# A change to a kernel

A Trainium2 kernel in raw Bass. Each change is traced through the code before it is run; then its result is given, and at the end why.

## The inputs

From the reference program:

~~~python
D_MODEL = 1024
BATCH = 1
SEQ = 256
DEPTH = 1
HEAD_DIM = 64
SWA_HEADS = 8
SWA_KV_HEADS = 2
SWA_GROUP = SWA_HEADS // SWA_KV_HEADS
WINDOW = 128
DIFF_HEADS = 4
DIFF_VDIM = 2 * HEAD_DIM
BLOCK = 128
D_FF = 2816
CONV_WIDTH = 3
RMS_EPS = 1e-6
NEG_INF = -1e30
SWA_Q = SWA_HEADS * HEAD_DIM
SWA_KV = SWA_KV_HEADS * HEAD_DIM
DIFF_QK = DIFF_HEADS * 2 * HEAD_DIM
DIFF_V = DIFF_HEADS * DIFF_VDIM
IN_COLS = SWA_Q + 2 * SWA_KV + 2 * DIFF_QK + DIFF_V + 2 * D_MODEL
MEM_LEN = 256
CONV_CH = 512
CONV_GROUPS = 8
MOBA_HEADS = 8
MOBA_HEAD_DIM = 64
MOBA_WIDTH = MOBA_HEADS * MOBA_HEAD_DIM
MOBA_BLOCK = 256
MOBA_TOPK = 3
MOBA_QCHUNK = 16
MEM_HEADS = 4
MEM_HEAD_DIM = 128
MEM_WIDTH = MEM_HEADS * MEM_HEAD_DIM
N_BRANCH = 3
IN_SPLITS = [CONV_CH, CONV_CH, CONV_CH, MOBA_WIDTH, MOBA_WIDTH, MOBA_WIDTH, MEM_WIDTH,
             D_MODEL, D_MODEL, D_MODEL]
IN_COLS_2 = sum(IN_SPLITS)
FFN_CONV_WIDTH = 3
EPS = 1e-6
_drawn_inputs = setup_inputs
def setup_inputs(seed=0):
    out = dict(first_inputs(seed))
    for name, value in second_inputs(seed + 1).items():
        if name != "x":
            out[name + "_2"] = value
    return out
def setup_inputs(seed=0):
    import zlib
    import numpy as np
    out = dict(_drawn_inputs(seed))
    spreads = {}
    factors = {'norm1_g': 8.0,
     'swa_sinks': 10.855,
     'diff_lambda': 2.778,
     'diff_subln_g': 8.0,
     'norm2_g': 6.901,
     'conv_b': 8.0,
     'g_mix_2': 3.044,
     'b_gate_2': 8.0,
     'conv_b_2': 24.376,
     'moba_q_gain_2': 32.643,
     'moba_k_gain_2': 31.266,
     'g_mem_2': 8.0,
     'memq_gain_2': 8.0,
     'memk_gain_2': 8.0,
     'g_ffn_2': 15.069,
     'ffn_conv_b_2': 21.249}
    for name, (base, spread) in spreads.items():
        noise = np.random.default_rng([zlib.crc32(name.encode()), seed]).standard_normal(out[name].shape)
        drawn = base * np.exp(spread * noise) if base else spread * noise
        out[name] = __import__('jax').numpy.asarray(drawn.astype(out[name].dtype))
    for name, factor in factors.items():
        out[name] = (out[name] * factor).astype(out[name].dtype)
    return out
~~~

## The kernel

This version passes the check below. Parts that the changes do not touch are left out, as marked.

~~~python
from contextlib import ExitStack
import numpy as np
import concourse.bass as bass
from concourse import mybir
ALU = mybir.AluOpType
ACT = mybir.ActivationFunctionType
F32 = mybir.dt.float32
F32R = mybir.dt.float32r
I32 = mybir.dt.int32
AX_X = mybir.AxisListType.X
P = 128
D = 1024
KT = D // P
S = 256
NT = S // P
UNIT = 2048
RAW, SPLIT = 4, 4
AHEAD = SPLIT - 1
F = 2816
FJ = F // 256
# ... lines 21 to 23 left out
LAM_INIT = 0.8 - 0.6
# ... lines 25 to 42 left out
    after = {WIN1 + at: (a,) for a, at in
             enumerate((3, 5, 7, 9, 11, 13, 14, 15, 16, 17, 18, 20, 24, 25, 27, 28), 8)}
# ... lines 45 to 49 left out
FIRST = 3
MEMKV, WIN1, BR1, WO1, FFN1 = 0, 4, 21, 25, 29
# ... lines 52 to 67 left out
ITEMS1 = {4: ("swa", 0), 5: ("swa", 1), 6: ("swa", 2), 7: ("swa", 3),
          8: ("diff", 0), 9: ("diff", 1), 10: ("diff", 2), 11: ("diff", 3)}
ITEMS2 = {11: ("moba", 0), 13: ("moba", 1), 15: ("moba", 2), 17: ("moba", 3), 19: ("mem", 0), 21: ("mem", 1)}
ITEM_NO = {("swa", i): i for i in range(4)}
ITEM_NO.update({("diff", i): 4 + i for i in range(4)})
ITEM_NO.update({("moba", i): 8 + i for i in range(4)})
ITEM_NO.update({("mem", i): 12 + i for i in range(2)})
# ... lines 75 to 82 stand in the diff
for _name, (_tiles, _heads, _, _) in NORMS.items():
# ... lines 84 to 89 stand in the diff
        if first <= w < first + n:
            b = 2 * ((w - first + 1) % 4)
            return (b, b + 1)
    for first, b in ((WO1, 4), (WO2, 6)):
        if first <= w < first + 4:
            return ((b + w - first) % 8,)
    return (w % 3 if w >= WIN2 else (w - WIN1) % 3,)
def build_evacuations():
    counts, done, last_in, before = {"act": 0, "dve": 0, "x1": 0, "x5": 0}, {}, {}, {}
# ... lines 99 to 106 left out
        before[w] = {last_in[b] for b in unit_banks(w) if b in last_in}
# ... lines 108 to 115 left out
MADE_IDENT, MADE_EPS, MADE_MATRICES, MADE_DIST, MADE_ALL = 2, 3, 8, 10, 17
def two_blocks(nc, t, out):
    ctx = ExitStack()
    with ctx:
        base = [(nc.sbuf_base + 63) // 64 * 64]
        def place(name, shape, dt, at=None):
# ... lines 122 to 130 left out
        hhi, _ = place("hhi", [P, KT, S], F32R)
        hlo, _ = place("hlo", [P, KT, S], F32R)
# ... lines 133 to 146 left out
        ident, _ = place("ident", [P, P], F32)
# ... lines 148 to 150 left out
        small, _ = place("small", [P, 256], F32)
        std, _ = place("std", [P, N_STAT], F32)
        rstd, _ = place("rstd", [P, N_STAT], F32)
# ... lines 154 to 168 left out
        sq_lo, _ = place("sq_lo", [P, KT, S], F32, at=scratch_at)
        sq_mid, _ = place("sq_mid", [P, KT, S], F32, at=scratch_at + 8 * S * 4)
# ... lines 171 to 177 left out
        ps = ctx.enter_context(nc.psum_tensor("ps", [P, 8, 512], F32))
        def f32(ap):
            return ap.bitcast(F32)
        mg = proj
        mem, mhi, mlo = proj, yhi, ylo
# ... lines 183 to 189 left out
        std_mix, r_sq, mix_mean = small[:, 158:160], small[:, 160:162], small[:, 162:164]
        sinks = small[:, 104:112]
        nmax, rsum, rinv = small[:, 112:116], small[:, 116:120], small[:, 120:124]
        neglam = small[:, 124:125]
        lam_d, lam_e, lam_s = small[:, 126:128], small[:, 128:130], small[:, 130:131]
        gdiff, gmoba, gmem = small[:, 131:132], small[:, 132:133], small[:, 133:134]
        eps = small[:, 134:135]
        eps_root = small[:, 140:141]
# ... lines 198 to 202 left out
        def sem(name):
            if name not in sems:
                sems[name] = ctx.enter_context(nc.semaphore(name))
            return sems[name]
        landed = [sem(f"raw_landed{i}") for i in range(RAW)]
        raw_done = sem("raw_done")
        hi_ready = sem("hi_ready")
        gemm_done = sem("gemm_done")
        emptied = {"act": sem("emptied_by_act"), "dve": sem("emptied_by_dve"),
                   "x1": sem("x1_ready"), "x5": sem("x5_ready")}
# ... lines 213 to 223 left out
        FF = [FFN1, FFN2]
        @block.sync
        def _(sp):
            def load(r, src, it=0):
                if r >= RAW:
                    sp.wait_ge(raw_done, it * BODY + (r - RAW + 1))
# ... lines 230 to 239 stand in the diff
                    sp.wait_ge(sem("hlo_ready"), KT)
                    sp.dma_start(memt[:, :, :], t["mem_rows"].rearrange("(a p) b -> p a b", p=P))\
# ... lines 242 to 256 left out
            for u in range(4):
                sp.wait_ge(sem("x6_ready"), u + 1)
# ... lines 259 to 261 left out
        def _(pool):
# ... lines 263 to 266 left out
                ins.then_inc(sem("const_made"), 1)
                pool.wait_ge(sem("const_made"), n)
            step(nc.gpsimd.memset(ident[:, :], 0.0))
            step(nc.gpsimd.affine_select(out=ident[:, :], in_=ident[:, :], compare_op=ALU.not_equal, fill=1.0,
                                         base=0, pattern=[[-1, P]], channel_multiplier=1))
# ... lines 272 to 303 left out
        def _(act):
# ... lines 305 to 309 left out
            def copy(dst, src, func=ACT.Copy, **kw):
                return nc.scalar.activation(dst, src, func, **kw)
            def round_unit(w, it=0):
                if w >= NW:
                    return
                r = RAW_OF[("w", w)]
                act.wait_ge(landed[r % RAW], it * (16 * BODY // RAW) + 16 * (r // RAW + 1))
                if w >= SPLIT:
                    act.wait_ge(gemm_done, it * BODY + (w - SPLIT + 1))
                copy(whi[:, w % SPLIT, :], raw[:, r % RAW, :]).then_inc(hi_ready, 1)
            def square(src, dst, i, ready=None):
                if ready is not None:
                    act.wait_ge(ready, i + 1)
                copy(dst[:, 2 * i:2 * i + 2, :], src[:, 2 * i:2 * i + 2, :], ACT.Square).then_inc(sem("sq_ready"), 1)
            def square_all(src, dst, ready=None):
                for i in range(4):
                    square(src, dst, i, ready)
            def root(name, preload=False, tokens=None):
                if preload:
                    copy(eps_root, eps, ACT.Sqrt)
                (c, n), (_, heads, bank, _) = STAT[name], NORMS[name]
                at = SUMMED.get(name, 0)
                act.wait_ge(sem(f"{name}_mean"), 1)
                if tokens is not None:
                    act.wait_ge(sem("eps_mem_made" if name == "memk" else "eps_mix_made"), 1)
                if tokens is None:
                    copy(std[:, c:c + n], ps[:, bank, at:at + n], ACT.Sqrt, bias=eps).then_inc(sem(f"{name}_std"), 1)
                    return
                def of(columns, tt):
                    return columns.rearrange("p (c t h) -> p t c h", t=NT, h=heads)[:, tt]
                for tt in range(NT):
                    copy(of(std[:, c:c + n], tt), of(ps[:, bank, 0:n], tt), ACT.Sqrt, bias=tokens[:, tt:tt + 1])\
                        .then_inc(sem(f"{name}_std"), 1)
# ... lines 343 to 353 left out
            def empty(w, dst, src, func=ACT.Copy, **kw):
                act.wait_ge(gemm_done, w + 1)
                copy(dst, src, func, **kw).then_inc(emptied["act"], 1)
            def pair(bank):
                return bank.rearrange("p (a b) -> p a b", a=2)
            def first_tile(i):
                act.wait_ge(sem("first_gain"), i + 1)
                if i == 0:
                    act.wait_ge(sem("x_turned"), 1)
                src = ps[:, TURN_BANK + i // 2, S * (i % 2):S * (i % 2) + S]
                copy(hhi[:, i, :], src, ACT.Identity, scale=gs1[:, i:i + 1], bias=mod[:, i:i + 1])
                copy(tmp[:, i, :], src, ACT.Identity, scale=gs1[:, i:i + 1], bias=mod[:, i:i + 1])\
                    .then_inc(sem("hhi_ready"), 1)
            def memory_tile(i):
                copy(mhi[:, i, :], mem[:, i, :], ACT.Identity, scale=col("g_mem_2", i)).then_inc(sem("mhi_ready"), 1)
            def memory_keys(i):
                empty(MEMKV + i, kmem[:, 2 * i:2 * i + 2, :], pair(ps[:, unit_banks(MEMKV + i)[0], :]))
            def memory_values(i):
                w = MEMKV + 2 + i
                empty(w, vmem[:, :, 256 * i:256 * i + 256], pair(ps[:, unit_banks(w)[0], :]))
# ... lines 374 to 382 stand in the diff
            copy(csig[:, :], cs[:, :], ACT.Sigmoid).then_inc(sem("csig_ready"), 1)
            act.wait_ge(sem("xt_landed"), 16)
# ... lines 385 to 416 stand in the diff
                n = ITEM_NO[item]
                act.wait_ge(sem("max_ready"), n + 1)
                for m in range(2):
                    for q, (a, b) in enumerate(item_spans(kind)):
                        src = ps[:, SCORE_BANK + m, a - 1:b - 1] if kind == "mem" else probs[:, m, a:b]
                        c = 2 * m + q
                        k = STAT["qm"][0] + 4 * i + c
# ... lines 424 to 451 left out
            for s in range(18):
                if s >= 1:
# ... lines 454 to 457 left out
                    elif kind == "kava":
                        act.wait_ge(gemm_done, w + 1)
# ... lines 460 to 469 left out
                    elif kind == "vd":
                        c = 256 * (k - 7)
# ... lines 472 to 479 stand in the diff
                    for tt in range(NT):
                        copy(memt[:, tt, :], memt[:, tt, :], ACT.Square, scale=D ** -0.5,
                             accum_out=mem_sq[:, tt:tt + 1]).then_inc(sem("mem_mean"), 1)
                if s == 14:
                    act.wait_ge(sem("mem_mean"), NT)
                    c = STAT["mem"][0]
                    copy(std[:, c:c + NT], mem_sq, ACT.Sqrt, bias=eps).then_inc(sem("mem_std"), 1)
                    root("diff")
                if s == 16:
                    act.wait_ge(sem("mem_rstd"), 1)
                    for tt in range(NT):
                        c = STAT["mem"][0] + tt
                        act.wait_ge(emptied["act"], EVACUATED[MEMKV + 3][1])
                        copy(vmem[:, tt, :], vmem[:, tt, :], scale=rstd[:, c:c + 1]).then_inc(sem("vmem_scaled"), 1)
                if s == 15:
                    for i in range(2):
# ... lines 496 to 501 stand in the diff
                        round_merged(k, 0)
                    if u < 2 * nbr - 1:
                        round_unit(b0 + u + AHEAD)
# ... lines 505 to 524 stand in the diff
                w0 = FF[f]
                func = (ACT.Gelu, ACT.Silu)[f]
                def pad_a(c, j, b, it=0):
                    if f:
                        return
                    act.wait_ge(gemm_done, it * BODY + (w0 + c + 1))
# ... lines 531 to 540 left out
                def round_product(j, b, it=0):
                    act.wait_ge(sem(f"glu_done{f}"), it * STEPS + (j + 1))
                    if j >= 2:
# ... lines 544 to 550 stand in the diff
                    if kind == "g":
                        pad_a(c - 1, j, j % 2, it)
                    if kind == "d" and j + 1 < FJ or kind == "a" and c == 2:
# ... lines 554 to 559 stand in the diff
                    for c, (kind, j) in enumerate(FFN_BODY):
                        slot(len(FFN_HEAD) + c, kind, j, it)
                for c, (kind, j) in enumerate(FFN_TAIL):
                    slot(3 * FJ - len(FFN_TAIL) + c, kind, j)
# ... lines 564 to 566 left out
            for s in range(27):
                if s == 2:
                    root("memk", tokens=eps_mem)
                if s >= 1:
                    w, k = WIN2 + s - 1, s - 1
                    kind, bank = IN2[k][0], ps[:, unit_banks(w)[0], :]
                    if kind in ("q", "k"):
                        act.wait_ge(gemm_done, w + 1)
                        copy(tmp[:, 2 * k:2 * k + 2, :], pair(bank), ACT.Square).then_inc(sem("qk_sq"), 1)
                        empty(w, proj[:, 2 * k:2 * k + 2, :], pair(bank))
                    elif kind == "v":
                        act.wait_ge(gemm_done, w + 1)
# ... lines 579 to 584 left out
                    elif kind == "qm":
                        c = 2 * (k - 6)
                        act.wait_ge(gemm_done, w + 1)
                        copy(conv_t[:, c:c + 2, :], pair(bank), ACT.Square).then_inc(sem("qm_sq"), 1)
# ... lines 589 to 592 left out
                    elif kind == "g":
                        act.wait_ge(gemm_done, w + 1)
# ... lines 595 to 615 stand in the diff
                if s == 9:
                    root("qm", tokens=eps_mix)
                if s in (14, 15):
                    i = s - 14
# ... lines 620 to 626 stand in the diff
            V = nc.vector
            link_n = 0
            def link(ins):
                nonlocal link_n
                link_n += 1
                ins.then_inc(sem("dve_step"), 1)
                dve.wait_ge(sem("dve_step"), link_n)
            def pair(bank):
                return bank.rearrange("p (a b) -> p a b", a=2)
            def fold_ada(a):
                r, m, q = RAW_OF[("ada", a)], a // 4, a % 4
                columns = (a, 8 + a) if a < 8 else (8 * m + 2 * q, 8 * m + 2 * q + 1)
                dve.wait_ge(landed[r % RAW], 16 * (r // RAW + 1))
# ... lines 640 to 644 left out
            def split_low(w, it=0, fold=True):
                if w >= NW:
                    return
                r = RAW_OF[("w", w)]
                dve.wait_ge(hi_ready, it * BODY + (w + 1))
                if w >= SPLIT:
                    dve.wait_ge(gemm_done, it * BODY + (w - SPLIT + 1))
                V.tensor_tensor(wlo[:, w % SPLIT, :], raw[:, r % RAW, :], f32(whi[:, w % SPLIT, :]),
                                ALU.subtract).then_inc(raw_done, 1)
                if fold:
                    fold_after(w)
# ... lines 656 to 659 left out
                    r += 1
            def gains(dst, m, name):
# ... lines 662 to 673 stand in the diff
            def invert(name, halves=1):
                c, n = STAT[name]
                dve.wait_ge(sem(f"{name}_std"), halves)
                V.reciprocal(rstd[:, c:c + n], std[:, c:c + n]).then_inc(sem(f"{name}_rstd"), 1)
            def spread(name, i=0):
                dve.wait_ge(sem(f"{name}_spread"), 1)
                _, heads, _, bank = NORMS[name]
# ... lines 681 to 703 left out
            def first_gain(i):
                fold_ada(i)
                dve.wait_ge(raw_done, RAW_OF["ada", i] + 1)
                V.scalar_tensor_tensor(out=gs1[:, i:i + 1], in0=mod[:, 8 + i:9 + i], scalar=1.0, in1=col("norm1_g", i),
                                       op0=ALU.add, op1=ALU.mult).then_inc(sem("first_gain"), 1)
            def first_low(i):
                dve.wait_ge(sem("hhi_ready"), i + 1)
                V.tensor_tensor(hlo[:, i, :], tmp[:, i, :], f32(hhi[:, i, :]), ALU.subtract).then_inc(sem("hlo_ready"), 1)
            def memory_low(i):
                dve.wait_ge(sem("mhi_ready"), i + 1)
                V.scalar_tensor_tensor(out=mlo[:, i, :], in0=mem[:, i, :], scalar=col("g_mem_2", i), in1=f32(mhi[:, i, :]),
                                       op0=ALU.mult, op1=ALU.subtract).then_inc(sem("mlo_ready"), 1)
            dve.wait_ge(sem("vec_landed"), 16)
            V.tensor_scalar(gdiff, col("diff_subln_g"), 1.0 - LAM_INIT, None, ALU.mult)
            V.tensor_scalar(gmoba, col("moba_q_gain_2"), col("moba_k_gain_2"), HD ** -0.5, ALU.mult, ALU.mult)
# ... lines 719 to 726 stand in the diff
            dve.wait_ge(sem("csig_ready"), 1)
            link(V.tensor_tensor(cs[:, :], cs[:, :], csig[:, :], ALU.mult))
            dve.wait_ge(sem("lam_landed"), 16)
            for i in range(2):
                V.tensor_tensor_reduce(out=lam_in[:, 2 * i, :], in0=lam_in[:, 2 * i, :], in1=lam_in[:, 2 * i + 1, :],
                                       scale=1.0, scalar=0.0, op0=ALU.mult, op1=ALU.add,
                                       accum_out=lam_d[:, i:i + 1]).then_inc(sem("lam_dots"), 1)
            dve.wait_ge(sem("const_made"), MADE_DIST)
# ... lines 735 to 747 left out
            split_low(WIN1 + 1, fold=False)
            first_gain(4)
            first_low(3)
            split_low(WIN1 + 2, fold=False)
            for i in (5, 6, 7):
# ... lines 753 to 761 stand in the diff
                if kind == "mem":
                    dve.wait_ge(sem("scores_done"), n + 1)
                else:
# ... lines 765 to 773 left out
                    if n == 0:
                        dve.wait_ge(sem("const_made"), MADE_ALL)
# ... lines 776 to 788 left out
                for q, (a, b) in enumerate(item_spans(kind)):
                    src = ps[:, SCORE_BANK:SCORE_BANK + 2, a - 1:b - 1] if kind == "mem" else probs[:, :, a:b]
# ... lines 791 to 832 left out
            def attention(items, s, w):
                if s - 1 in items:
                    empty_pt(items[s - 1])
                if s in items:
                    scores(items[s])
                    split_low(w, fold=False)
                    normalise(items[s])
                    fold_after(w)
            for s in range(18):
                if s not in ITEMS1:
                    split_low(WIN1 + s + AHEAD)
# ... lines 844 to 849 stand in the diff
                    invert("diff")
                if s == 15:
# ... lines 852 to 856 left out
                if s == 16:
                    for i in range(2):
                        dve.wait_ge(sem("ydhi_ready"), i + 1)
                        c = slice(4 + 2 * i, 6 + 2 * i)
                        V.tensor_tensor(ylo[:, c, :], proj[:, QD + 2 * i:QD + 2 * i + 2, :], f32(yhi[:, c, :]),
                                        ALU.subtract).then_inc(sem("ydlo_ready"), 1)
            def merge(w, b, nbr, k, by_bank=False):
                r, half = b % nbr, b // nbr
                dve.wait_ge(sem("first_bank_done") if by_bank else gemm_done, k + 1 if by_bank else w + 1)
                for i, bank in enumerate(unit_banks(w)):
                    if by_bank and i == 1:
                        dve.wait_ge(gemm_done, w + 1)
# ... lines 869 to 890 left out
            def low_merged(k, half):
                for i in range(2):
                    dve.wait_ge(sem("mghi_ready"), 4 * k + 2 * half + i + 1)
                    c = slice(4 * half + 2 * i, 4 * half + 2 * i + 2)
                    V.scalar_tensor_tensor(out=hlo[:, c, :], in0=mg[:, c, :], scalar=0.5, in1=f32(hhi[:, c, :]),
                                           op0=ALU.mult, op1=ALU.subtract).then_inc(sem("mglo_ready"), 1)
            def merge_all(b0, nbr, o0, k):
                for u in range(1, 2 * nbr):
# ... lines 899 to 901 left out
                    if u < 2 * nbr - 1:
                        split_low(b0 + u + AHEAD)
                merge(b0 + 2 * nbr - 1, 2 * nbr - 1, nbr, k, by_bank=True)
                low_merged(k, 1)
                split_low(o0 + AHEAD - 1)
                split_low(o0 + AHEAD)
            merge_all(BR1, 2, WO1, 0)
            dve.wait_ge(sem("x_landed"), 16)
# ... lines 910 to 929 stand in the diff
                w0 = FF[f]
                table = col(("conv_w", "ffn_conv_w_2")[f], n=88).rearrange("p (a b) -> p a b", b=22)
# ... lines 932 to 934 left out
                def convolve(j, b, it=0):
# ... lines 936 to 939 left out
                    if f:
                        if j < 2:
                            dve.wait_ge(sem("spread_r_ready"), 1)
                        dve.wait_ge(gemm_done, it * BODY + (w0 + (3 * j - 1 if j else 0) + 1))
# ... lines 944 to 948 left out
                    for tap in range(3):
                        for c in range(2):
                            dst = fc[:, b, S * c:S * c + S]
                            src = fa[:, b, c, tap:tap + S]
                            if tap == 0:
                                V.tensor_scalar(dst, src, cw[:, b, 0, c:c + 1], cw[:, b, 3, c:c + 1],
                                                ALU.mult, ALU.add).then_inc(conv_step, 1)
# ... lines 956 to 962 left out
                def gate_it(c, j, b, it=0):
                    dve.wait_ge(sem(f"act_done{f}"), it * STEPS + (j + 1))
                    dve.wait_ge(gemm_done, it * BODY + (w0 + c + 1))
# ... lines 966 to 968 left out
                        .then_inc(sem(f"glu_done{f}"), 1)
                    dve.wait_ge(sem(f"fhi_ready{f}"), it * STEPS + (j + 1))
# ... lines 971 to 982 stand in the diff
                    for c, (kind, j) in enumerate(FFN_BODY):
                        slot(len(FFN_HEAD) + c, kind, j, it)
                for c, (kind, j) in enumerate(FFN_TAIL):
                    slot(3 * FJ - len(FFN_TAIL) + c, kind, j)
            def w_down_summed(f, u):
                if u < 3:
                    dve.wait_ge(sem(f"bank_summed{f}"), u + 1)
                else:
                    dve.wait_ge(gemm_done, FF[f] + 3 * FJ)
# ... lines 992 to 1004 left out
            def mix_norm():
                c = STAT["final"][0]
                r = rstd[:, c:c + NT]
                invert("final")
                dve.wait_ge(sem("final_rstd"), 1)
                link(V.tensor_tensor(r_sq, r, r, ALU.mult))
                V.tensor_tensor(mix_mean, r_sq, ps[:, NORMS["mix"][2], SUMMED["mix"]:SUMMED["mix"] + NT], ALU.mult)\
                    .then_inc(sem("mix_scaled"), 1)
                dve.wait_ge(sem("mix_std"), 1)
                m = STAT["mix"][0]
                link(V.tensor_tensor(std_mix, std[:, c:c + NT], std[:, m:m + NT], ALU.mult))
                V.reciprocal(rstd[:, m:m + NT], std_mix).then_inc(sem("mix_rstd"), 1)
# ... lines 1017 to 1024 stand in the diff
                    for i in range(2):
                        r = spread("memk", i)
# ... lines 1027 to 1039 stand in the diff
                    norm_h(2, lambda c: V.scalar_tensor_tensor(out=tmp[:, c, :], in0=x[:, c, :], scalar=mix_gain(c), in1=r,
                                                               op0=ALU.mult, op1=ALU.mult))
                if s == 7:
                    r = spread("final")
# ... lines 1044 to 1066 left out
                if kind == "cb":
                    h = k - 12
                    dve.wait_ge(emptied["dve"], EVACUATED[w - 2][1])
                    for tap in range(3):
                        for i in range(2):
                            c = 2 * h + i
                            src, wt = conv_u[:, c, tap:tap + S], col("conv_w_2", 4 * tap + c)
# ... lines 1074 to 1091 left out
            for u in range(4):
                w = WO2 + u
                dve.wait_ge(gemm_done, w + 1)
                V.tensor_tensor(x[:, 2 * u:2 * u + 2, :], x[:, 2 * u:2 * u + 2, :], pair(ps[:, unit_banks(w)[0], :]),
                                ALU.add).then_inc(sem("x5_ready"), 1)
                low_scaled(1, 2 * u, lambda c: col("g_ffn_2", c))
                low_scaled(1, 2 * u + 1, lambda c: col("g_ffn_2", c))
# ... lines 1099 to 1106 stand in the diff
                w_down_summed(1, u)
                V.tensor_tensor(x[:, 2 * u:2 * u + 2, :], x[:, 2 * u:2 * u + 2, :], pair(ps[:, 4 + u, :]),
                                ALU.add).then_inc(sem("x6_ready"), 1)
        @block.tensor
        def _(pe):
            mm = nc.tensor.matmul
# ... lines 1113 to 1125 left out
            def channels(w, i, width, ah, al, kts, last=False, bank=None, signal=None):
                b = unit_banks(w)[i // 2] if bank is None else bank
                for kt in range(kts):
                    ins = three(ps[:, b, S * (i % 2):S * (i % 2) + S], wt(whi, w, kt, P * i, P, width),
                                wt(wlo, w, kt, P * i, P, width), ah[:, kt, :], al[:, kt, :], kt == 0, kt == kts - 1)
                if last:
                    ins.then_inc(gemm_done, 1)
                if signal is not None:
                    ins.then_inc(signal, 1)
            def positions(w, tt, c, n, out_, last=False, h=(hhi, hlo)):
# ... lines 1136 to 1139 left out
                if last:
                    ins.then_inc(gemm_done, 1)
            def both_channels(w, ready, bank=None, h=(hhi, hlo)):
                b = unit_banks(w)[0] if bank is None else bank
                for kt in range(KT):
                    pe.wait_ge(ready[0], ready[1] + (kt // ready[2]) + 1)
                    for i in range(2):
                        for n, (w_, a_) in enumerate(((whi, h[0]), (whi, h[1]), (wlo, h[0]))):
                            ins = mm(ps[:, b, S * i:S * i + S], wt(w_, w, kt, P * i, P, 256), a_[:, kt, :],
                                     start=kt == 0 and i == 0 and n == 0, stop=kt == KT - 1 and n == 2,
                                     skip_group_check=True)
                ins.then_inc(gemm_done, 1)
            def statistics(name, src, ready=None):
                tiles, heads, bank, _ = NORMS[name]
# ... lines 1154 to 1162 stand in the diff
                    if c % 2 == 0:
                        pe.wait_ge(ready[0], ready[1] + c // 2 + 1)
                    for tt in range(NT):
                        if heads:
                            at = (c * NT + tt) * heads
                            ins = mm(ps[:, bank, at:at + heads], src[:, c, P * tt:P * tt + P], mean, start=True, stop=True)
                        else:
                            ins = mm(ps[:, bank, tt:tt + 1], src[:, c, P * tt:P * tt + P], mean,
                                     start=c == 0 and tt == 0, stop=c == KT - 1, skip_group_check=True)
                ins.then_inc(sem(f"{name}_mean"), 1)
            def broadcast(name, first=0):
                tiles, heads, _, bank = NORMS[name]
                at = STAT[name][0]
                pe.wait_ge(sem(f"{name}_rstd"), 1)
# ... lines 1177 to 1187 stand in the diff
                for w, kt in START_STEPS:
                    w += WIN1
                    if w not in begun:
                        begin(w)
                        begun.add(w)
                    pe.wait_ge(sem("hlo_ready"), kt + 1)
                    b = unit_banks(w)[0]
                    first, last = kt == 0, kt == KT - 1
# ... lines 1196 to 1198 left out
                    if IN1[w - WIN1] == "kava":
                        for tt in range(NT):
                            ins = three(ps[:, b, S + P * tt:S + P * tt + P], wt(whi, w, kt, P, P, 256),
                                        wt(wlo, w, kt, P, P, 256), hhi[:, kt, P * tt:P * tt + P],
                                        hlo[:, kt, P * tt:P * tt + P], False, last, weights_move=True,
                                        skip_group_check=True)
                    if last:
                        ins.then_inc(gemm_done, 1)
            def memory_values(u):
                w = MEMKV + 2 + u
                begin(w)
                for tt in range(NT):
                    positions(w, tt, 0, 256, ps[:, unit_banks(w)[0], 256 * tt:256 * tt + 256], last=tt == 1, h=(mhi, mlo))
# ... lines 1212 to 1216 left out
            pe.wait_ge(sem("const_made"), MADE_MATRICES)
            for tt in range(NT):
                pe.wait_ge(sem("xn_ready"), tt + 1)
                for c in range(KT):
                    at = S * (c % 2) + P * tt
# ... lines 1222 to 1331 left out
            def branch(w, tile0, waits, last=False):
# ... lines 1333 to 1335 left out
                for i in range(4):
                    channels(w, i, 512, yhi[:, tile0:tile0 + 4, :], ylo[:, tile0:tile0 + 4, :], 4, last=i == 3,
                             signal=sem("first_bank_done") if last and i == 1 else None)
            def project_merged(o0, k, name=None):
                for u in range(4):
                    begin(o0 + u)
# ... lines 1342 to 1347 stand in the diff
                    statistics(name, mg)
                    broadcast(name)
            for u in range(4):
                branch(BR1 + u, 4 * (u % 2), [(sem("ylo_ready"), 4)] if u == 0 else [(sem("ydlo_ready"), 2)], last=u == 3)
            project_merged(WO1, 0, "two")
            def ffn(f):
                w0 = FF[f]
# ... lines 1355 to 1401 left out
            for s in range(26):
# ... lines 1403 to 1411 left out
                if s == 0:
                    begin(w)
                    both_channels(w, (sem("glo_ready"), 0, 1), h=h)
                    continue
                if s == 8:
                    pe.wait_ge(sem("hlo_ready"), 3 * KT)
                slot(w, ITEMS2, s, halves)
                if s == 1:
# ... lines 1420 to 1433 stand in the diff
                    pe.wait_ge(sem("x3_ready"), 1)
                    statistics("qm", conv_t, (sem("qm_sq"), 0))
            for u in range(6):
                r = u % 3
                branch(BR2 + u, 4 * r, [[(sem("yclo_ready"), 2)], [(sem("ylo_ready"), 8)], [(sem("ylo_ready"), 10)]][r], last=u == 5)
# ... lines 1439 to 1492 left out
~~~

## The check

Each version is built for the chip and then run in the instruction-level simulator with its race detector on. The run must end, and the outputs must be finite and agree with the reference within bounds. A version can fail by a data race, a semaphore race, a deadlock, NaN or inf, wrong values, a read of memory that it has not written, or a refusal by the build. The simulator fills memory that was never written with NaN and refuses most reads of bytes that still belong to an earlier tile.

## Change 1, to the kernel above

~~~diff
--- before.py
+++ after.py
@@ -75,8 +75,8 @@
 Y_TILE = {"swa": 0, "moba": 4}
 SCORE_BANK, PT_BANKS, PV_BANK = 4, (3, 6), 7
 TURN_BANK = 4
-START_STEPS = ([(0, kt) for kt in range(4)] + [(1, kt) for kt in range(4)] + [(0, 4), (1, 4)]
-               + [(2, kt) for kt in range(5)] + [(w, kt) for kt in (5, 6, 7) for w in range(FIRST)])
+START_STEPS = ([(0, kt) for kt in range(3)] + [(1, kt) for kt in range(3)] + [(0, 3), (1, 3)]
+               + [(2, kt) for kt in range(4)] + [(w, kt) for kt in (4, 5, 6, 7) for w in range(FIRST)])
 NORMS = {"mem": (KT, 0, 3, 3), "one": (KT, 0, 6, 6), "two": (KT, 0, 3, 3), "final": (KT, 0, 3, 6), "mix": (KT, 0, 3, 3),
          "ffn2": (KT, 0, 3, 3), "memk": (4, 1, 4, 4), "diff": (4, 1, 4, 4), "qk": (8, 2, 4, 4), "qm": (4, 1, 6, None)}
 STAT, N_STAT = {}, 0
@@ -84,6 +84,8 @@
     STAT[_name] = (N_STAT, NT * (_tiles * _heads or 1))
     N_STAT += STAT[_name][1]
 SUMMED = {"two": 0, "final": 0, "mix": 2, "ffn2": 0}
+SQUARES = {"two": 0, "final": 5, "mix": 9, "ffn2": 13}
+LAST_TILE_BANK = 0
 BCAST = 256
 def unit_banks(w):
     for first, n in ((BR1, 4), (BR2, 6)):
@@ -230,10 +232,17 @@
                 dst = raw[:, r % RAW:r % RAW + 1, :] if len(src.shape) == 3 else raw[:, r % RAW, :]
                 sp.dma_start(dst, src).then_inc(landed[r % RAW], 16)
             sp.dma_start(vec[:, :], t["vectors"]).then_inc(sem("vec_landed"), 16)
-            sp.dma_start(mem[:, 0:KT, :].rearrange("p a b -> p (a b)"), t["mem_2"]).then_inc(sem("mem_landed"), 16)
+            for i in range(4):
+                sp.dma_start(mem[:, 2 * i:2 * i + 2, :].rearrange("p a b -> p (a b)"), t["mem_2"][:, 2 * S * i:2 * S * i + 2 * S])\
+                    .then_inc(sem(f"mem_landed{i}"), 16)
             for r, (kind, n) in enumerate(PLAN):
-                if (kind, n) == ("w", MEMKV + 1):
+                if r == 1:
+                    sp.wait_ge(sem("mem_landed3"), 16)
                     sp.dma_start(xt[:, :, :], t["x_rows"].rearrange("(a p) b -> p a b", p=P)).then_inc(sem("xt_landed"), 16)
+                if r == 2:
+                    sp.wait_ge(landed[0], 16)
+                if r == 3:
+                    sp.wait_ge(sem("xt_landed"), 16)
                 if (kind, n) == ("w", WIN1 + 6):
                     sp.dma_start(x[:, :, :].rearrange("p a b -> p (a b)"), t["x"]).then_inc(sem("x_landed"), 16)
                 if (kind, n) == ("w", WIN1 + 10):
@@ -374,9 +383,12 @@
             def first_mean(tt):
                 copy(xn[:, tt, :], xt[:, tt, :], ACT.Square, scale=D ** -0.5, accum_out=mean_sq[:, tt:tt + 1])\
                     .then_inc(sem("mean_sq"), 1)
+            act.wait_ge(sem("const_made"), MADE_EPS)
+            copy(small[:, 164:165], eps, ACT.Sigmoid)
             act.wait_ge(sem("vec_landed"), 16)
-            act.wait_ge(sem("mem_landed"), 16)
             for i in range(KT):
+                if i % 2 == 0:
+                    act.wait_ge(sem(f"mem_landed{i // 2}"), 16)
                 memory_tile(i)
             round_unit(MEMKV)
             act.wait_ge(sem("c_landed"), 16)
@@ -385,32 +397,30 @@
             first_mean(0)
             first_mean(1)
             round_unit(MEMKV + 1)
-            act.wait_ge(sem("const_made"), MADE_EPS)
             copy(eps_root, eps, ACT.Sqrt)
             act.wait_ge(sem("mean_sq"), NT)
             c_one = STAT["one"][0]
             copy(std[:, c_one:c_one + NT], mean_sq, ACT.Sqrt, bias=eps).then_inc(sem("one_std"), 1)
-            memory_keys(0)
             round_unit(MEMKV + 2)
             act.wait_ge(sem("one_rstd"), 1)
             for tt in range(NT):
                 copy(xn[:, tt, :], xt[:, tt, :], scale=rstd[:, c_one + tt:c_one + tt + 1]).then_inc(sem("xn_ready"), 1)
-            memory_keys(1)
+            memory_keys(0)
             round_unit(MEMKV + 3)
             first_tile(0)
             first_tile(1)
-            memory_values(0)
+            memory_keys(1)
             round_unit(WIN1)
             first_tile(2)
+            memory_values(0)
+            round_unit(WIN1 + 1)
+            first_tile(3)
             memory_values(1)
-            first_tile(3)
-            round_unit(WIN1 + 1)
+            round_unit(WIN1 + 2)
             first_tile(4)
-            round_unit(WIN1 + 2)
             first_tile(5)
-            act.wait_ge(sem("lam_dots"), 2)
-            copy(lam_e, lam_d, ACT.Exp).then_inc(sem("lam_exp"), 1)
             first_tile(6)
+            round_unit(WIN1 + 3)
             first_tile(7)
             def exps(item):
                 kind, i = item
@@ -472,8 +482,11 @@
                         empty(w, vtok[:, :, c:c + 256], pair(bank))
                     else:
                         empty(w, gate[:, 2 * (k - 9):2 * (k - 9) + 2, :], pair(bank), ACT.Tanh, scale=0.5)
-                if s not in ITEMS1:
+                if s not in ITEMS1 and s:
                     round_unit(WIN1 + s + AHEAD)
+                if s == 4:
+                    act.wait_ge(sem("lam_dots"), 2)
+                    copy(lam_e, lam_d, ACT.Exp).then_inc(sem("lam_exp"), 1)
                 attention(ITEMS1, s, WIN1 + s + AHEAD)
                 if s == 12:
                     act.wait_ge(sem("memt_landed"), 16)
@@ -496,6 +509,9 @@
                         act.wait_ge(sem("diff_out"), i + 1)
                         copy(yhi[:, 4 + 2 * i:6 + 2 * i, :], proj[:, QD + 2 * i:QD + 2 * i + 2, :])\
                             .then_inc(sem("ydhi_ready"), 1)
+            def square_last(src, dst, c, ready):
+                act.wait_ge(sem(ready), c - 2)
+                copy(dst[:, c, :], src[:, c, :], ACT.Square).then_inc(sem("sq_ready"), 1)
             def merge_and_project(b0, nbr, o0, k, name, gain=None):
                 for u in range(1, 2 * nbr):
                     if u == nbr:
@@ -505,20 +521,24 @@
                 round_merged(k, 1)
                 round_unit(o0 + AHEAD - 1)
                 for u in range(4):
-                    if u < 3 or gain:
-                        round_unit(o0 + u + AHEAD)
+                    round_unit(o0 + u + AHEAD)
+                    if u == 3:
+                        copy(eps_root, eps, ACT.Sqrt)
                     if gain:
                         scaled_tile(1, 2 * u, gain)
                         scaled_tile(1, 2 * u + 1, gain)
-                    square(x, mg, u, sem(name))
+                    if u == 3 and not gain:
+                        square_last(x, mg, 6, name)
+                        square_last(x, mg, 7, name)
+                    else:
+                        square(x, mg, u, sem(name))
             def round_merged(k, half):
                 for i in range(2):
                     act.wait_ge(sem("merged"), 4 * k + 2 * half + i + 1)
                     c = 4 * half + 2 * i
                     copy(hhi[:, c:c + 2, :], mg[:, c:c + 2, :], scale=0.5).then_inc(sem("mghi_ready"), 1)
             merge_and_project(BR1, 2, WO1, 0, "x1_ready")
-            root("two", preload=True)
-            round_unit(WO1 + 3 + AHEAD)
+            root("two")
             act.wait_ge(raw_done, ada_folded(3))
             round_h(1, shift=mod[:, 24:32])
             def ffn(f):
@@ -544,7 +564,9 @@
                         act.wait_ge(gemm_done, it * BODY + (w0 + 3 * j - 1))
                     copy(fhi[:, b, :], fp[:, b, :]).then_inc(sem(f"fhi_ready{f}"), 1)
                 def slot(c, kind, j, it=0):
-                    round_unit(w0 + c + AHEAD, it)
+                    before_last = c == 3 * FJ - 2
+                    if not before_last:
+                        round_unit(w0 + c + AHEAD, it)
                     if f and c == 1:
                         act.wait_ge(sem("ffn2_spread"), 1)
                         copy(spread_r[:, :], ps[:, NORMS["ffn2"][3], BCAST:BCAST + S]).then_inc(sem("spread_r_ready"), 1)
@@ -554,6 +576,8 @@
                         k = j + 1 if kind == "d" else 0
                         activate(k, k % 2, it)
                         round_product(k, k % 2, it)
+                    if before_last:
+                        round_unit(w0 + c + AHEAD, it)
                 for c, (kind, j) in enumerate(FFN_HEAD):
                     slot(c, kind, j)
                 with act.Fori(0, FFN_LOOPS) as it:
@@ -595,21 +619,22 @@
                         g = 2 * (k - 14)
                         copy(gate[:, g, :], bank[:, 0:S], ACT.Tanh, scale=0.5, bias=half_bg[:, g:g + 1])
                         empty(w, gate[:, g + 1, :], bank[:, S:2 * S], ACT.Tanh, scale=0.5, bias=half_bg[:, g + 1:g + 2])
+                if s == 4:
+                    root("final", preload=True)
+                    act.wait_ge(sem("mix_scaled"), 1)
+                    copy(std[:, STAT["mix"][0]:STAT["mix"][0] + NT], mix_mean, ACT.Sqrt, bias=eps)\
+                        .then_inc(sem("mix_std"), 1)
                 if s not in ITEMS2:
                     round_unit(WIN2 + s + AHEAD)
                 attention(ITEMS2, s, WIN2 + s + AHEAD)
                 if s == 0:
+                    square_all(x, sq_mid)
                     copy(memk_sq[:, :, :], kmem[:, :, :], ACT.Square).then_inc(sem("memk_sq"), 2)
-                    square_all(x, sq_mid)
+                if s == 1:
                     for c in range(KT):
                         ins = copy(sq_lo[:, c, :], x[:, c, :], ACT.Square, scale=col("final_g", c))
                         if c % 2:
                             ins.then_inc(sem("sq_ready"), 1)
-                if s == 3:
-                    root("final", preload=True)
-                    act.wait_ge(sem("mix_scaled"), 1)
-                    copy(std[:, STAT["mix"][0]:STAT["mix"][0] + NT], mix_mean, ACT.Sqrt, bias=eps)\
-                        .then_inc(sem("mix_std"), 1)
                 if s == 5:
                     root("qk", tokens=eps_mix)
                     round_h(2)
@@ -620,7 +645,7 @@
                     act.wait_ge(emptied["dve"], EVACUATED[WIN2 + 12 + i][1])
                     copy(yhi[:, 2 * i:2 * i + 2, :], conv_t[:, 2 * i:2 * i + 2, :]).then_inc(sem("ychi_ready"), 1)
             merge_and_project(BR2, 3, WO2, 1, "x5_ready", gain=lambda c: col("g_ffn_2", c))
-            root("ffn2", preload=True)
+            root("ffn2")
             ffn(1)
         @block.vector
         def _(dve):
@@ -662,12 +687,13 @@
                 dve.wait_ge(raw_done, ada_folded(m))
                 link(V.scalar_tensor_tensor(out=dst, in0=mod[:, 8 * m:8 * m + 8], scalar=1.0, in1=col(name, n=8),
                                             op0=ALU.add, op1=ALU.mult))
-            def sum_squares(name, n, src, i):
-                dve.wait_ge(sem("sq_ready"), 4 * n + i + 1)
+            def sum_squares(name, base, src, i):
+                dve.wait_ge(sem("sq_ready"), base + i + 1)
+                last = 6 if name == "two" else KT - 1
                 for c in (2 * i, 2 * i + 1):
-                    if c:
+                    if 0 < c <= last:
                         ins = V.tensor_tensor(src[:, 0, :], src[:, 0, :], src[:, c, :], ALU.add)
-                        if c < KT - 1:
+                        if c < last:
                             link(ins)
                         else:
                             ins.then_inc(sem(f"{name}_summed"), 1)
@@ -719,8 +745,9 @@
             V.tensor_scalar(gmem, col("memq_gain_2"), col("memk_gain_2"), P ** -0.5, ALU.mult, ALU.mult)
             V.tensor_scalar(half_bg, col("b_gate_2", n=24), 0.5, None, ALU.mult)
             V.tensor_tensor(fgm, col("final_g", n=8), col("g_mix_2", n=8), ALU.mult).then_inc(sem("fgm_made"), 1)
-            dve.wait_ge(sem("mem_landed"), 16)
             for i in range(KT):
+                if i % 2 == 0:
+                    dve.wait_ge(sem(f"mem_landed{i // 2}"), 16)
                 memory_low(i)
             split_low(MEMKV, fold=False)
             dve.wait_ge(sem("c_landed"), 16)
@@ -753,9 +780,6 @@
                 first_gain(i)
                 first_low(i - 1)
             first_low(7)
-            dve.wait_ge(sem("lam_exp"), 1)
-            link(V.tensor_tensor(lam_s, lam_e[:, 0:1], lam_e[:, 1:2], ALU.subtract))
-            link(V.tensor_scalar(neglam, lam_s, LAM_INIT, -1.0, ALU.add, ALU.mult))
             def scores(item):
                 kind, i = item
                 n = ITEM_NO[item]
@@ -844,6 +868,10 @@
                 if s - 2 in ITEMS1:
                     low_pv(ITEMS1[s - 2])
                 attention(ITEMS1, s, WIN1 + s + AHEAD)
+                if s == 5:
+                    dve.wait_ge(sem("lam_exp"), 1)
+                    link(V.tensor_tensor(lam_s, lam_e[:, 0:1], lam_e[:, 1:2], ALU.subtract))
+                    link(V.tensor_scalar(neglam, lam_s, LAM_INIT, -1.0, ALU.add, ALU.mult))
                 if s == 14:
                     invert("mem")
                     V.tensor_scalar(eps_mem, mem_sq, EPS, EPS, ALU.add, ALU.mult).then_inc(sem("eps_mem_made"), 1)
@@ -910,20 +938,27 @@
             dve.wait_ge(raw_done, ada_folded(2))
             for u in range(4):
                 w = WO1 + u
-                dve.wait_ge(gemm_done, w + 1)
+                if u < 3:
+                    dve.wait_ge(gemm_done, w + 1)
+                else:
+                    dve.wait_ge(sem("tile_six_done"), 1)
                 bank = ps[:, unit_banks(w)[0], :]
                 for i in range(2):
                     c = 2 * u + i
+                    if c == KT - 1:
+                        sum_squares("two", SQUARES["two"], mg, 2)
+                        sum_squares("two", SQUARES["two"], mg, 3)
+                        dve.wait_ge(gemm_done, w + 1)
+                        bank = ps[:, LAST_TILE_BANK, 0:2 * S]
                     ins = V.scalar_tensor_tensor(out=x[:, c, :], in0=bank[:, S * i:S * i + S],
                                                  scalar=mod[:, 16 + c:17 + c], in1=x[:, c, :], op0=ALU.mult, op1=ALU.add)
-                ins.then_inc(sem("x1_ready"), 1)
+                    if u == 3 or i == 1:
+                        ins.then_inc(sem("x1_ready"), 1)
                 if u == 0:
                     gains(gs2, 4, "norm2_g")
-                if u >= 1:
-                    sum_squares("two", 0, mg, u - 1)
                 if u in (1, 2):
+                    sum_squares("two", SQUARES["two"], mg, u - 1)
                     split_low(w + AHEAD)
-            sum_squares("two", 0, mg, 3)
             norm_wide(1, "two", x, lambda c: gs2[:, c:c + 1], shift=mod[:, 24:32])
             split_low(WO1 + 3 + AHEAD)
             def ffn(f):
@@ -971,12 +1006,16 @@
                     V.tensor_tensor(flo[:, b, :], fp[:, b, :], f32(fhi[:, b, :]), ALU.subtract)\
                         .then_inc(sem(f"flo_ready{f}"), 1)
                 def slot(c, kind, j, it=0):
-                    split_low(w0 + c + AHEAD, it)
+                    before_last = c == 3 * FJ - 2
+                    if not before_last:
+                        split_low(w0 + c + AHEAD, it)
                     if kind == "g":
                         convolve(j, j % 2, it)
                     if kind == "d" and j + 1 < FJ or kind == "a" and c == 2:
                         k = j + 1 if kind == "d" else 0
                         gate_it(3 * k if k else 1, k, k % 2, it)
+                    if before_last:
+                        split_low(w0 + c + AHEAD, it)
                 for c, (kind, j) in enumerate(FFN_HEAD):
                     slot(c, kind, j)
                 with dve.Fori(0, FFN_LOOPS) as it:
@@ -1017,8 +1056,16 @@
                 link(V.tensor_tensor(eps_mix, std_mix, std_mix, ALU.mult))
                 V.tensor_scalar(eps_mix, eps_mix, EPS, None, ALU.mult).then_inc(sem("eps_mix_made"), 1)
             for s in range(27):
+                if s == 4:
+                    mix_norm()
                 if s not in ITEMS2:
                     split_low(WIN2 + s + AHEAD)
+                if s == 0:
+                    for i in range(4):
+                        sum_squares("final", SQUARES["final"], sq_mid, i)
+                if s == 1:
+                    for i in range(4):
+                        sum_squares("mix", SQUARES["mix"], sq_lo, i)
                 if s == 2:
                     invert("memk", NT)
                 if s == 3:
@@ -1027,13 +1074,6 @@
                         V.scalar_tensor_tensor(out=kmem[:, 2 * i:2 * i + 2, :], in0=kmem[:, 2 * i:2 * i + 2, :],
                                                scalar=gmem, in1=r,
                                                op0=ALU.mult, op1=ALU.mult).then_inc(sem("kmem_ready"), 1)
-                if s == 1:
-                    for i in range(4):
-                        sum_squares("final", 1, sq_mid, i)
-                    for i in range(4):
-                        sum_squares("mix", 2, sq_lo, i)
-                if s == 3:
-                    mix_norm()
                 if s == 5:
                     invert("qk", NT)
                     r = spread("mix")
@@ -1099,8 +1139,8 @@
                 if u >= 1:
                     split_low(w + AHEAD)
                 if u >= 1:
-                    sum_squares("ffn2", 3, mg, u - 1)
-            sum_squares("ffn2", 3, mg, 3)
+                    sum_squares("ffn2", SQUARES["ffn2"], mg, u - 1)
+            sum_squares("ffn2", SQUARES["ffn2"], mg, 3)
             invert("ffn2")
             ffn(1)
             for u in range(4):
@@ -1154,9 +1194,14 @@
                 mean = mean_64[:, 0:P:64] if heads == 2 else (mean_128 if heads else mean_d)[:, 0:1]
                 if name in SUMMED:
                     pe.wait_ge(sem(f"{name}_summed"), 1)
-                    for tt in range(NT):
-                        at = SUMMED[name] + tt
-                        ins = mm(ps[:, bank, at:at + 1], src[:, 0, P * tt:P * tt + P], mean, start=True, stop=True)
+                    parts = (0, KT - 1) if name == "two" else (0,)
+                    for c in parts:
+                        if c:
+                            pe.wait_ge(sem("sq_ready"), SQUARES["two"] + 5)
+                        for tt in range(NT):
+                            at = SUMMED[name] + tt
+                            ins = mm(ps[:, bank, at:at + 1], src[:, c, P * tt:P * tt + P], mean,
+                                     start=c == 0 and tt == 0, stop=c == parts[-1], skip_group_check=True)
                     ins.then_inc(sem(f"{name}_mean"), 1)
                     return
                 for c in range(tiles):
@@ -1177,11 +1222,10 @@
                 for c in range(first, tiles if heads else 1):
                     for tt in range(NT):
                         b, to = (bank + (c - first) // 2, S * (c % 2)) if heads else (bank, BCAST)
-                        rows = P // (heads or 1)
-                        for h in range(heads or 1):
-                            k = at + (c * NT + tt) * (heads or 1) + h
-                            ins = mm(ps[rows * h:rows * h + rows, b, to + P * tt:to + P * tt + P],
-                                     rstd[:, k:k + 1].to_broadcast([P, rows]), ident[:, :], start=True, stop=True)
+                        n = heads or 1
+                        k = at + (c * NT + tt) * n
+                        column = rstd[:, k:k + n].unsqueeze(2).to_broadcast([P, n, P // n])
+                        ins = nc.tensor.transpose(ps[:, b, to + P * tt:to + P * tt + P], column, ident[:, :])
                 ins.then_inc(sem(f"{name}_spread"), 1)
             def first_units():
                 begun = set()
@@ -1342,6 +1386,10 @@
                     if u == 0:
                         both_channels(o0, (sem("mglo_ready"), 4 * k, 2))
                         continue
+                    if name and u == 3:
+                        channels(o0 + u, 0, 256, hhi, hlo, KT, signal=sem("tile_six_done"))
+                        channels(o0 + u, 1, 256, hhi, hlo, KT, last=True, bank=LAST_TILE_BANK)
+                        continue
                     for i in range(2):
                         channels(o0 + u, i, 256, hhi, hlo, KT, last=i == 1)
                 if name:
@@ -1420,14 +1468,14 @@
                     statistics("memk", memk_sq, (sem("memk_sq"), 0))
                 if s == 2:
                     broadcast("memk")
+                if s == 3:
                     statistics("mix", sq_lo)
                     statistics("final", sq_mid)
-                if s == 3:
-                    broadcast("mix")
-                    broadcast("final")
                 if s == 4:
                     pe.wait_ge(sem("kmem_ready"), 2)
                     statistics("qk", tmp, (sem("qk_sq"), 0))
+                    broadcast("mix")
+                    broadcast("final")
                 if s == 5:
                     broadcast("qk", first=4)
                 if s == 8:
~~~

### Trace

1. Hunks in order.
- START_STEPS: new kt grouping. SQUARES and LAST_TILE_BANK = 0 added.
- SP: `mem` in four DMAs on `mem_landed0..3`; `xt` load at r == 1; waits at r = 1, 2, 3.
- ACT start: Sigmoid preload into `small[:, 164:165]`, reordered tiles, rounds and evacuations; WIN1+3 rounded before the loop; `lam_e` at s == 4.
- ACT merge: `square_last`, Sqrt preload inside the loop, round of WO1+6 earlier.
- ACT and DVE FFN slot c = 31: rounding and split go last.
- ACT second half: `mix` squares and `final`/`mix` roots at other s.
- DVE: `sum_squares` bases, neglam at s == 5, tile 7 of WO1 from bank 0, `mix_norm` at s == 4.
- PE: two-part statistics, broadcast by transpose, `tile_six_done`, mix/final order.

2. START_STEPS. Unit 0 gets kt 0,1,2,3 then 4..7; unit 1 the same; unit 2 gets 0..3 then 4..7. That is 4+4+4+12 = 24 pairs, each unit ascending, so first at kt 0 and last at kt 7 remain right. Units finish in order 0, 1, 2.

3. SP waits. Can one wait on something SP issues later? `mem_landed3` and `xt_landed` are issued before their waits; `landed[0]` at r == 2 follows raw 0's load, and raw 4 is the next user of that slot. Consumers of tile i wait `mem_landed{i // 2}` on both ACT and DVE. Slices of 2·S = 512 columns cover 2048. Closed.

4. ACT start against DVE and PE. Banks: w=0 bank 2, w=1 bank 0, w=2 bank 1, w=3 bank 2, WIN1..+2 banks 0, 1, 2. Evacuation order on ACT stays keys 0, keys 1, values 0, values 1, so the counted waits keep their meaning. Keys 0 now follows `xn_ready`, so PE's turn is not held by keys 0. The new order is tile 2, values 0, round WIN1+1, tile 3, values 1, round WIN1+2. DVE's `split_low(WIN1 + 1)` precedes `first_gain(4)`, `first_low(3)`; tile 3 needs only `first_gain` 4, which tile order puts earlier. Round WIN1+2 precedes tile 4, matching DVE's `split_low(WIN1 + 2)` before `first_low(4)`.

5. Round WIN1+3 = 7 waits gemm_done 4, the four memory units, and its raw load. DVE runs `first_gain(7)` before `first_low(6)`, and tile 6 precedes the round, so every ada up to 7 is folded without tile 7. Ada 8 comes after WIN1+3. The loop skips s == 0 through `and s`, so there is no double round. PE's full interleaving is left out.

6. `small[:, 164:165]`: does another view hold that column? Printed views end at 164 (`mix_mean = ... 162:164`), but lines 183-189 and 198-202 are left out. Nothing printed overlaps; the source `eps` is covered by the moved `MADE_EPS` wait, which also serves the later Sqrt.

7. Lambda. ACT writes `lam_e` at s = 4; DVE forms neglam at s = 5 after item 5. The first diff item is s = 8, so neglam precedes it on DVE, with `link` waits between.

8. WO1, tile by tile. x1_ready: u = 0, 1, 2 give 1, 2, 3; tile 6 gives 4; tile 7 gives 5. `square_last` waits c - 2 = 4 and 5. sq_ready: 3 from pairs, 4 and 5 from the last two. DVE before tile 7 waits base+3 = 3 and base+4 = 4; 4 needs only tile 6's increment, already attached at i = 0. No cycle. `last = 6` makes c = 6 signal `two_summed` and leaves c = 7 out; PE adds src[:, 7] after sq_ready 5.

9. Bank 0 for tile 7. BR1+3 (w = 24) used banks 0 and 1. WO1's first unit waits `mglo_ready` up to 4, and DVE sends those after its merges, so bank 0 is read out. Tile 7 lands at columns 256..511 of bank 0, and DVE reads `bank[:, S * i:...]` with i = 1: the same bytes, after gemm_done 29. Tile 6 sits in bank 7 while PE writes bank 0: different banks, no collision. x1_ready 4 still means bank 7 is read. The next bank-0 writer is w = 29, whose activations depend on the norm that needs tile 7's x. WO2's call is left out; with the name default of None it keeps the old path, and DVE's unchanged x5 loop fits that.

10. Two-part statistics. tt = 0 starts and clears bank 3's bits; tt = 1 has start False and overwrites; c = 7 adds to both. The Trainium skill's PSUM page gives exactly this for a start on the first matmul in a bank. For mix (columns 2, 3) then final (0, 1), final's start clears bits and not mix's data.

11. SQUARES. two uses 1..5, final 6..9, mix 10..13, ffn2 14..17. ACT issues square_all at s = 0, sq_lo's four at s = 1, then four in WO2: counts agree.

12. Round of w = 31 at u = 3 waits gemm_done 28 (WO1+2), which shares whi slot 3. The raw load needs the earlier fold done by `split_low` of 28. No cycle with x1_ready 4.

13. Second half. DVE s = 0 waits sq 9 from ACT s = 0; DVE s = 1 waits 13 from ACT s = 1. PE s = 3 needs both sums, available. ACT s = 4 empties unit 3 (qk_sq 4), then root final on `final_mean`; DVE `mix_norm` answers with `mix_scaled`, takes `mix_std`, gives `mix_rstd`. PE at s = 4 does qk statistics, then both broadcasts; DVE reads spread mix at s = 5 and final at 7. kmem_ready 2 comes from DVE s = 3, and qk's bank 4 is free after it. The squares live until PE s = 3; printed writes by then go to tmp, proj, kmem and memk_sq, among others.

14. FFN c = 31: w0+34 = 63 waits gemm_done 60, no later than the product's own inputs require. Both engines keep unit order. The second FFN passes NW and returns.

15. Broadcast. The column is [P, n, P/n] with step 0 inside; the transpose gives partition h·(P/n)+r the value rstd[:, k+h], as the old rows did. Both sides are fp32, output is one 128×128 block in PSUM, legal for TensorE. A shape check on the three-dimensional operand cannot be seen.

16. Weighing. No printed line fails. The riskiest new access is tile 7 in bank 0, closed by `dve.wait_ge(gemm_done, w + 1)` and by the `mglo_ready` waits. Residual doubts are column 164 and the builder's view of the broadcast transpose operand. The forecast is a pass.

Verdict before the run: it passes the check (chance of passing: 77 in 100).

### Result

The version was refused by the build.

~~~text
AssertionError: matmul: the stationary operand (lhsT) lowers to [[68, 128], [1, 1], [0, 128]], which must be a [K, M] pattern with exactly one free dimension (got 3 dims including the partition dim); slice or rearrange lhsT so its free dims merge (the compiler back end: "RHS AP can only have one free dimension")
  line 1538, in kernel: two_blocks(nc, tensors, out)
  line 1150, in two_blocks: @block.tensor
  line 1375, in _: broadcast("diff")
  line 1228, in broadcast: ins = nc.tensor.transpose(ps[:, b, to + P * tt:to + P * tt + P], column, ident[:, :])
~~~

## Trying a fix

The message says that the stationary operand of `nc.tensor.transpose` in `broadcast("diff")` has two free dimensions where one is allowed. `diff` has one head, so n = 1 and `unsqueeze(2).to_broadcast([P, n, P // n])` gives [P, 1, 128]: partition step 68 (the width of `rstd`), then [1, 1] and [0, 128]. The line `column = ...` of the change set it off. Step 15 of the trace called the operand legal and left only a shape check open. Dropping the unit dimension is not enough: `qk` has two heads, and [1, 2], [0, 64] cannot merge. A repair has to supply a [P, columns] operand for every name. One transpose per head, of `rstd[:, k:k + 1]` broadcast to `rows` columns, does so inside `broadcast`, the one printed place with this operand.

~~~diff
--- before.py
+++ after.py
@@ -1223,8 +1223,9 @@
                     for tt in range(NT):
                         b, to = (bank + (c - first) // 2, S * (c % 2)) if heads else (bank, BCAST)
-                        n = heads or 1
-                        k = at + (c * NT + tt) * n
-                        column = rstd[:, k:k + n].unsqueeze(2).to_broadcast([P, n, P // n])
-                        ins = nc.tensor.transpose(ps[:, b, to + P * tt:to + P * tt + P], column, ident[:, :])
+                        rows = P // (heads or 1)
+                        for h in range(heads or 1):
+                            k = at + (c * NT + tt) * (heads or 1) + h
+                            ins = nc.tensor.transpose(ps[rows * h:rows * h + rows, b, to + P * tt:to + P * tt + P],
+                                                      rstd[:, k:k + 1].to_broadcast([P, rows]), ident[:, :])
                 ins.then_inc(sem(f"{name}_spread"), 1)
             def first_units():
~~~

Each operand is now [P, rows] with a single free dimension of step 0, the shape that the matmul before the change already took. Output partitions, columns and semaphore counts equal the old ones, and nothing accumulates there. The new risks are the 64-row transposes of `qk` at partition 64 and whatever the refusal hid, since the build had stopped before any run: column 164 of `small`, or a race in the reordered starts. A pass is more likely than not. Chance of passing: 72 in 100.

The patched version was refused by the build.

~~~text
DOES NOT COMPILE: (Matmult: I-6471)Source Kernel "kernel:"File "kernel.py",line 1228 [INTERNAL_ERROR] [NCC_IBIR151] PSUM partition on transpose matrix multiplication outputs must be 0, got partition 64 instead!
[cut]
~~~

### A second try, on top of the first

The first fault is gone: the build accepted the operand shape and stopped at a second fault that the first try brought in by splitting the transpose per head. The message says that a transposing matmul must write PSUM from partition 0 and got 64. In `broadcast("qk", first=4)` `heads` is 2, so `rows` is 64 and h = 1 writes `ps[64:128, ...]`. One transpose over both heads would start at partition 0 but needs the refused two-dimensional operand. A repair can supply the second head's rows by an operation allowed at partition 64. The ordinary matmul against `ident`, which stood there before the change, is one; only two-headed `qk` needs it. Names with one head or none keep one transpose each, with 128 rows from partition 0.

~~~diff
--- before.py
+++ after.py
@@ -1226,6 +1226,10 @@
                         for h in range(heads or 1):
                             k = at + (c * NT + tt) * (heads or 1) + h
-                            ins = nc.tensor.transpose(ps[rows * h:rows * h + rows, b, to + P * tt:to + P * tt + P],
-                                                      rstd[:, k:k + 1].to_broadcast([P, rows]), ident[:, :])
+                            out_ = ps[rows * h:rows * h + rows, b, to + P * tt:to + P * tt + P]
+                            column = rstd[:, k:k + 1].to_broadcast([P, rows])
+                            if rows == P:
+                                ins = nc.tensor.transpose(out_, column, ident[:, :])
+                            else:
+                                ins = mm(out_, column, ident[:, :], start=True, stop=True)
                 ins.then_inc(sem(f"{name}_spread"), 1)
             def first_units():
~~~

Every transpose now has 128 rows and starts at partition 0, and `qk` uses the matmuls of the version that passed, with the same outputs and the same single increment of `qk_spread`. No count or slot moves. What remains is what a build refusal can hide: the simulator has not yet run the reordered starts, the split last unit of WO1 or column 164 of `small`. The trace found these closed apart from the left-out lines. Chance of passing: 80 in 100.

The patched version passed the check.

The run confirms the two-headed matmul and the single-headed transposes together, in the simulator and not on a chip. The patch cures both refusals and gives up the transpose for `qk`: 16 matmuls return where the change had 8 transposes. It adds no wait. The hunks outside `broadcast` passed as one set; no run tested any of them alone. "keep one transpose each" is false if read per name: `diff` issues 4 · 2 = 8.

## Why change 1 failed

The build requires a stationary operand that lowers to exactly one free dimension, and here a dimension of size 1 was counted. The rule comes from the first message, which quotes the compiler back end.

The second run adds a rule: the output of a transposing matmul, float32 as here, must start at PSUM partition 0. An ordinary float32 matmul may start at partition 64, as the passing versions show. Before the change, a column with one free dimension and an ordinary matmul per head kept these lines within both rules.

On a chip. The build refuses this version, so no program exists and nothing reaches a chip.

The trace in hindsight. Step 15 went wrong: "legal for TensorE. A shape check on the three-dimensional operand cannot be seen." Legality was concluded from dtype, output size and values, while the free dimensions of the stationary operand were noticed and then set aside. Step 16 kept them only as a residual doubt behind tile 7 in bank 0, and its sentence "No printed line fails" is false: the refused `nc.tensor.transpose(...)` line stands in the printed diff.

The removed lines gave the contrast. The old code looped over heads with a separate matmul for each, a sign that one instruction might not express the two-head form. Restoring the loop but keeping the transpose in it, as the first try did, met the second refusal; the patched version takes the old instruction for two heads as well. That a size-1 dimension was counted here, and that a float32 transpose output must start at partition 0, could be known only with the build's rules at hand.

To carry over. When a change merges several matmuls into one transpose or matmul through a broadcast view, write out the [step, count] list of the stationary operand and check that it has exactly one free dimension; here a size-1 dimension was counted too. When a matmul becomes a float32 transpose, check also that its PSUM output starts at partition 0.
